# A change to a kernel

A Trainium2 kernel in raw Bass. Each change is traced through the code before it is run; then its result is given, and at the end why.

## The inputs

From the reference program:

~~~python
D_MODEL = 1024
BATCH = 1
SEQ = 512
DEPTH = 2
DEC_BATCH = 8
DEC_SEQ = 4
PAST_LEN = 512
PAGE_SIZE = 128
N_EVEN = (DEPTH + 1) // 2
N_ODD = DEPTH // 2
SSM_HEADS = 16
SSM_HEAD_DIM = 64
D_SSM = SSM_HEADS * SSM_HEAD_DIM
SSM_GROUPS = 2
D_STATE = 128
SSD_CONV = 4
SSD_CHUNK = 128
CONV_DIM = D_SSM + 2 * SSM_GROUPS * D_STATE
ATT_HEADS = 16
ATT_HEAD_DIM = 64
D_ATT = ATT_HEADS * ATT_HEAD_DIM
Q_BLOCK = 128
SB_SCALE = ATT_HEAD_DIM ** -0.5
SB_BIAS_INIT = -6.0
_S0 = D_SSM
_S1 = _S0 + CONV_DIM
_S2 = _S1 + SSM_HEADS
_S3 = _S2 + D_ATT
_S4 = _S3 + D_ATT
SPLIT_EVEN = (_S0, _S1, _S2, _S3, _S4)
IN_EVEN = _S4 + D_ATT
D_SC = D_MODEL
SC_WIDTH = 3
N_EXPERT_GROUPS = 4
EXPERTS_PER_GROUP = 8
N_EXPERTS = N_EXPERT_GROUPS * EXPERTS_PER_GROUP
TOP_K = 2
D_EXPERT = 256
RMS_EPS = 1e-6
kernel_name = "hybrid_ssd_stickbreak_shortconv_hmoe_step"
~~~

The reference program's inputs, by name, type and shape:

~~~text
x_prompt: float32 [1, 512, 1024]
x_sample: float32 [8, 4, 1024]
c_prompt: float32 [1, 1024]
c_sample: float32 [8, 1024]
state_ssm: float32 [1, 8, 16, 64, 128]
state_ssd_conv: float32 [1, 8, 3, 1536]
cache_k: float32 [1, 40, 128, 16, 64]
cache_v: float32 [1, 40, 128, 16, 64]
page_table: int32 [8, 4]
state_short_conv: float32 [1, 8, 2, 1024]
ada_w: float32 [2, 1024, 6144]
ada_b: float32 [2, 6144]
ln_mix_g: float32 [2, 1024]
ln_ffn_g: float32 [2, 1024]
mix_w_in: float32 [1, 1024, 5648]
mix_w_out: float32 [1, 2048, 1024]
ssd_conv_w: float32 [1, 4, 1536]
ssd_conv_b: float32 [1, 1536]
ssd_dt_bias: float32 [1, 16]
ssd_a_log: float32 [1, 16]
ssd_d: float32 [1, 16]
ssd_norm_g: float32 [1, 1024]
sb_bias: float32 [1, 16]
sc_w_in: float32 [1, 1024, 3072]
sc_conv_w: float32 [1, 3, 1024]
sc_w_out: float32 [1, 1024, 1024]
moe_w_group: float32 [2, 1024, 4]
moe_b_group: float32 [2, 4]
moe_w_router: float32 [2, 1024, 32]
moe_b_router: float32 [2, 32]
moe_w_gate: float32 [2, 32, 1024, 256]
moe_w_up: float32 [2, 32, 1024, 256]
moe_w_down: float32 [2, 32, 256, 1024]
final_g: float32 [1024]
~~~

## The kernel

This version passes the check below. Parts that the changes do not touch are left out, as marked.

~~~python
from contextlib import ExitStack
import concourse.bass as bass
from concourse import mybir
F32 = mybir.dt.float32
F32R = mybir.dt.float32r
I32 = mybir.dt.int32
ALU = mybir.AluOpType
ACT = mybir.ActivationFunctionType
AX_X = mybir.AxisListType.X
P = 128
D = 1024
KT = D // P
TP = 512
NB, NQ = 8, 4
TS = NB * NQ
# ... lines 16 to 22 left out
XT = 12
# ... lines 24 to 26 left out
CAP = 64
OVB = -(-((2 * T - 1) // CAP) // 4) * 4
# ... lines 29 to 41 left out
class Chain:
    def __init__(self, eng, sem):
        self.eng, self.sem, self.n = eng, sem, 0
# ... lines 45 to 54 left out
class Trunk:
    def __init__(self, nc, ctx, io):
        self.nc, self.ctx, self.io = nc, ctx, io
        self.phase_sems = []
        self.offset = {}
        sb = self.sb
        self.xT = sb("xT", [P, KT, T])
        self.hT = sb("hT", [P, KT, T])
        self.mod = sb("mod", [P, 96, NC9])
        self.small = sb("small", [P, N_SMALL])
        self.ident = sb("ident", [P, P])
        self.ones = sb("ones", [P, P])
        self.neg_ones = sb("neg_ones", [P, P])
        self.neg_tri = sb("neg_tri", [P, P])
        self.tri_le = sb("tri_le", [P, P])
        self.tri_lt = sb("tri_lt", [P, P])
        self.same = sb("same", [TS, TS])
        self.tri_same = sb("tri_same", [TS, TS])
        self.member = sb("member", [TS, NB])
        self.hT_r = self.split_view("hT", [P, KT, T])
        self.acc = self.sb("acc", [P, T])
        self.w_ready = [self.sem(f"w_ready{b}") for b in range(2)]
        self.w_hi = [self.sem(f"w_hi{b}") for b in range(2)]
        self.w_lo = [self.sem(f"w_lo{b}") for b in range(2)]
        self.mm_done = [[self.sem(f"mm_done{b}{t}") for t in range(2)] for b in range(2)]
        self.ps_free = [[self.sem(f"ps_free{b}{t}") for t in range(2)] for b in range(2)]
        self.phase_sems = []
        self.rounds = 0
    def sb(self, name, shape, dt=F32, ctx=None):
        self.offset[name] = -(-self.nc.sbuf_base // 32) * 32
        return (ctx or self.ctx).enter_context(self.nc.sbuf_tensor(name, shape, dt))
# ... lines 86 to 89 left out
    def sem(self, name):
        one = self.nc.alloc_semaphore(name=name)
        self.phase_sems.append(one)
        return one
# ... lines 94 to 104 left out
    nc, io = k.nc, k.io
# ... lines 106 to 156 left out
class Part:
    def __init__(self, w, steps, products, take, scalar_takes_all=False, beside=None):
        self.source = w
        self.w, self.rounds, self.products, self.take = w.rearrange("(k p) n -> p k n", p=P), steps // 2, products, take
        self.scalar_takes_all, self.beside = scalar_takes_all, beside
def feature_products(nc, x_hi, x_lo, kt):
    def products(hi, lo, t, ps):
        for h in range(2):
            cols = slice(h * HALF, (h + 1) * HALF)
            for j in range(kt):
                f = slice(t * P, (t + 1) * P)
                for n, (w, x) in enumerate(((hi, x_hi), (hi, x_lo), (lo, x_hi))):
                    last = nc.tensor.matmul(ps[:, h, 0:HALF], w[:, j, f], x(j)[:, cols],
                                            start=(j == 0 and n == 0), stop=(j == kt - 1 and n == 2))
# ... lines 171 to 186 stand in the diff
    def aim(self, w):
        self.first, self.ahead = w.rearrange("(k p) n -> p k n", p=P), False
    def load(self, sp):
        for b in range(2):
            sp.dma_start(self.raw[b][:, :, :], self.first[:, :, b * 256:(b + 1) * 256]).then_inc(self.k.w_ready[b], 16)
    def split_first(self, pool):
        k = self.k
        self.ahead = True
        pool.wait_ge(k.w_ready[0], 16 * (k.rounds + 1))
        k.nc.gpsimd.tensor_copy(self.hi[0][:, :, :], self.raw[0][:, :, :]).then_inc(k.w_hi[0], 1)
        pool.wait_ge(k.w_hi[0], k.rounds + 1)
        k.nc.gpsimd.tensor_tensor(self.lo[0][:, :, :], self.raw[0][:, :, :], self.hi[0][:, :, :], ALU.subtract)\
         .then_inc(k.w_lo[0], 1)
        pool.wait_ge(k.w_lo[0], k.rounds + 1)
class HeldSlot:
    def __init__(self, k, w_z, w_x, at):
        self.k = k
        self.w_z, self.first = (w.rearrange("(k p) n -> p k n", p=P) for w in (w_z, w_x))
        view = lambda name, dt, offset: k.nc.alloc_sbuf_tensor_at(name, [P, KT, 256], dt, offset=offset)
        self.raw, self.lo, self.hi = [view("held_w", F32, at)], [view("held_w_r", F32R, at)], [
            view("held_hi", F32R, at + 8192)]
        self.ready, self.upper, self.lower, self.used, self.kept = (
            k.sem("zp_" + n) for n in ("ready", "upper", "lower", "used", "kept"))
    def load(self, sp, n):
        if n:
            sp.wait_ge(self.used, 4 * n)
        if n < 4:
            sp.dma_start(self.raw[0][:, :, :], self.w_z[:, :, n * 256:(n + 1) * 256]).then_inc(self.ready, 16)
        else:
            sp.dma_start(self.raw[0][:, :, :], self.first[:, :, 0:256]).then_inc(self.k.w_ready[0], 16)
    def high(self, act, n):
        k = self.k
        if n < 4:
            act.wait_ge(self.ready, 16 * (n + 1))
            k.nc.scalar.activation(self.hi[0][:, :, :], self.raw[0][:, :, :], ACT.Copy).then_inc(self.upper, 1)
        else:
            act.wait_ge(k.w_ready[0], 16 * (k.rounds + 1))
            k.nc.scalar.activation(self.hi[0][:, :, :], self.raw[0][:, :, :], ACT.Copy).then_inc(k.w_hi[0], 1)
    def low(self, dve, n):
# ... lines 226 to 232 left out
    def products(self, pe, n, ps, h_hi, h_lo):
        nc = self.k.nc
        pe.wait_ge(self.lower, n + 1)
        for t in range(2):
            f = slice(t * P, (t + 1) * P)
            for h in range(2):
                cols = slice(h * HALF, (h + 1) * HALF)
                u = 4 * n + 2 * t + h
                if u >= 2:
                    pe.wait_ge(self.kept, u - 1)
# ... lines 243 to 247 left out
    def keep(self, act, n, ps, zs):
        for t in range(2):
            for h in range(2):
                act.wait_ge(self.used, 4 * n + 2 * t + h + 1)
                self.k.nc.scalar.activation(zs[:, 2 * n + t, h * HALF:(h + 1) * HALF], ps[h][:, 0:HALF], ACT.Copy)\
                    .then_inc(self.kept, 1)
# ... lines 254 to 258 left out
        self.ahead = True
class Begun:
    def __init__(self, k, name):
        self.k, self.stack = k, ExitStack()
        self.ps = [[k.ps(f"{name}_ps{b}{t}", [P, 2, 512], self.stack) for t in range(2)] for b in range(2)]
    def products(self, pe, slots, x_hi, x_lo, low, count):
# ... lines 265 to 268 left out
        for j in range(KT):
            pe.wait_ge(low, count(j))
# ... lines 271 to 280 left out
def phase_project(k, name, kt, parts, slots=None, next_w=None, begun=None):
    nc = k.nc
    base = k.rounds
    with ExitStack() as ctx:
        slots = slots or Slots(k, name, kt, parts[0].source, ctx)
        raw, lo, hi = slots.raw, slots.lo, slots.hi
# ... lines 287 to 311 left out
        with nc.Block() as block:
            @block.sync
            def _(sp):
# ... lines 315 to 318 left out
                for n, part in enumerate(parts):
                    a = 1 if n == 0 else 0
                    if part.rounds - a > 0:
                        with sp.Fori(0, part.rounds - a) as i:
                            for b in range(2):
                                sp.wait_ge(k.mm_done[b][1], i + (firsts[n] + a))
                                sp.dma_start(raw[b][:, :, :], part.w[:, :, bass.ds(i * 512 + (a * 512 + b * 256), 256)])\
                                  .then_inc(k.w_ready[b], 16)
                if next_w is not None:
                    slots.aim(next_w)
                    slots.ahead = True
                    for b in range(2):
                        sp.wait_ge(k.mm_done[b][1], k.rounds)
                        sp.dma_start(raw[b][:, :, :], slots.first[:, :, b * 256:(b + 1) * 256]).then_inc(k.w_ready[b], 16)
# ... lines 333 to 342 left out
            def _(dve):
                def low(b, r):
# ... lines 345 to 364 left out
            def _(act):
                def high(b, r):
                    act.wait_ge(k.w_ready[b], r * 16)
                    nc.scalar.activation(hi[b][:, :, :], raw[b][:, :, :], ACT.Copy).then_inc(k.w_hi[b], 1)
# ... lines 369 to 386 left out
def copies_to(nc, dst, first=0, pad=0):
    def at(tile):
# ... lines 389 to 391 left out
class AdaWeights:
    COLS = 2048
    def __init__(self, k, name, parts, slots, ctx, at=None):
        self.k, self.parts, self.slots = k, parts, slots
        if at is None:
            self.w = k.sb(f"{name}_w", [P, slots, self.COLS], ctx=ctx)
            self.rows = k.sb(f"{name}_rows", [P, 512], ctx=ctx)
        else:
            self.w = k.nc.alloc_sbuf_tensor_at(f"{name}_w", [P, slots, self.COLS], F32, offset=at)
            self.rows = k.nc.alloc_sbuf_tensor_at(f"{name}_rows", [P, 512], F32, offset=at + slots * self.COLS * 4)
        self.ready = [k.sem(f"{name}_ready{j}") for j in range(slots)]
        self.used, self.copied, self.turned, self.out, self.folded = (
            k.sem(f"{name}_{n}") for n in ("used", "copied", "turned", "out", "folded"))
    def load(self, sp, part, j):
        layer, third = self.parts[part]
        slot = (part * KT + j) % self.slots
        sp.dma_start(self.w[:, slot, :], self.k.io["ada_w"][layer][j * P:(j + 1) * P,
                                                                  third * self.COLS:(third + 1) * self.COLS])\
          .then_inc(self.ready[slot], 16)
# ... lines 411 to 441 left out
def phase_start(k, ada, h_hi, slots, begun):
# ... lines 443 to 446 left out
    with ExitStack() as ctx:
# ... lines 448 to 452 left out
        with nc.Block() as block:
# ... lines 454 to 480 left out
            def _(act):
# ... lines 482 to 489 left out
                nc.scalar.activation(ada.rows[:, :], ps, ACT.Copy).then_inc(ada.copied, 1)
                act.wait_ge(k.w_ready[0], 16 * (k.rounds + 1))
                nc.scalar.activation(slots.hi[0][:, :, :], slots.raw[0][:, :, :], ACT.Copy).then_inc(k.w_hi[0], 1)
                for j in range(KT):
                    act.wait_ge(s["scaled"], j + 1)
                    nc.scalar.activation(h_hi[:, j, 0:TP], k.hT[:, j, 0:TP], ACT.Identity,
                                         bias=k.mod[:, shift0 + j, 0:1]).then_inc(s["high"], 1)
                    if j == 1:
                        act.wait_ge(s["samples"], 1)
                        nc.scalar.activation(h_hi[:, 0:KT, TP:T], k.hT[:, :, TP:T], ACT.Copy).then_inc(s["high"], 1)
                act.wait_ge(k.w_ready[1], 16 * (k.rounds + 1))
                nc.scalar.activation(slots.hi[1][:, :, :], slots.raw[1][:, :, :], ACT.Copy).then_inc(k.w_hi[1], 1)
            @block.vector
            def _(dve):
# ... lines 504 to 524 left out
                def low(j):
                    dve.wait_ge(s["high"], j + 1 if j < 2 else j + 2)
                    V.scalar_tensor_tensor(out=k.hT_r[:, j, 0:TP], in0=k.hT[:, j, 0:TP], scalar=k.mod[:, shift0 + j, 0:1],
                                           in1=h_hi[:, j, 0:TP], op0=ALU.add, op1=ALU.subtract).then_inc(s["low"], 1)
# ... lines 529 to 540 left out
                dve.wait_ge(s["high"], 3)
                V.tensor_tensor(k.hT_r[:, :, TP:T], k.hT[:, :, TP:T], h_hi[:, 0:KT, TP:T], ALU.subtract).then_inc(s["low"], 1)
# ... lines 543 to 550 left out
                dve.wait_ge(s["low"], KT + 1)
    slots.ahead = True
def phase_qkv(k, vtok, h_hi, slots, begun):
    nc = k.nc
    def scaled(first, scale):
        at = lambda tile: by_half(k.qk[:, bass.ds(tile + first, 1), :].rearrange("p a t -> p (a t)"))
# ... lines 557 to 576 left out
def phase_attention_prompt(k, vtok, mixT, qn, kn, ada):
# ... lines 578 to 590 left out
    kept, stored = k.sem("qk_kept"), k.sem("kv_stored")
    def at(step):
        return step // 4, 3 - step % 4
    with ExitStack() as ctx:
# ... lines 595 to 615 left out
        with nc.Block() as block:
            @block.sync
            def _(sp):
                stores = [(k.io["kT"], k.kT)] + [(k.io["v"][a:a + m, :], vtok[0:m, i, :])
                                                 for i, (a, m) in enumerate(TOK)]
                for m in range(len(ada.parts) * KT):
                    if m >= ada.slots:
                        sp.wait_ge(ada.used, m - ada.slots + 1)
                        if stores:
                            sp.dma_start(*stores.pop()).then_inc(stored, 16)
                    ada.load(sp, m // KT, m % KT)
                sp.wait_ge(stored, 16 * (1 + TT))
# ... lines 628 to 682 left out
            def _(dve):
# ... lines 684 to 696 left out
                def low(step):
# ... lines 698 to 724 left out
            def _(act):
# ... lines 726 to 747 left out
                nc.scalar.activation(neg_tri_r[:, :], k.neg_tri[:, :], ACT.Copy).then_inc(s["signs"], 1)
                nc.scalar.activation(neg_ones_r[:, :], k.neg_ones[:, :], ACT.Copy).then_inc(s["signs"], 1)
# ... lines 750 to 756 left out
                for dst, src in ((qn, k.qT), (kn, k.kT)):
                    nc.scalar.activation(dst[:, :, :, :], src[:, :, TP:T].rearrange("p k (b q) -> p k b q", q=NQ),
                                         ACT.Copy).then_inc(kept, 1)
                act.wait_ge(kept, 2)
# ... lines 761 to 776 left out
def phase_attention_sample(k, mixT, qn, kn, zs, h_hi, held):
# ... lines 778 to 791 left out
    with ExitStack() as ctx:
# ... lines 793 to 816 left out
        with nc.Block() as block:
# ... lines 818 to 1000 left out
            def _(act):
# ... lines 1002 to 1022 left out
                for t in range(ROUNDS):
# ... lines 1024 to 1030 left out
                    nc.scalar.activation(wT[:, t % 2, :, :], tr_ps[:, :, :], ACT.Copy).then_inc(s["wt"], 1)
# ... lines 1032 to 1037 left out
def phase_ssd_project(k, xc, zs, dt_tok, h_hi, held):
    nc, io = k.nc, k.io
    loaded, kept_done, stored, own_d, mult, conv, sample = (
        k.sem("cv_" + n) for n in ("loaded", "kept", "stored", "own_d", "mult", "conv", "sample"))
# ... lines 1042 to 1045 left out
    with ExitStack() as ctx:
        held.second(ctx)
        raw = k.sb("cv_raw", [P, XT, 3 + T], ctx=ctx)
        raw_s = k.sb("cv_raws", [P, XT, NB, 3 + NQ], ctx=ctx)
        tmp = k.sb("cv_tmp", [P, XT, NB, NQ], ctx=ctx)
        kept = k.sb("cv_kept", [P, XT, 3 + TS], ctx=ctx)
# ... lines 1052 to 1060 left out
        def begin(sp):
            sp.dma_start(held.raw[1][:, :, :], held.first[:, :, 256:512]).then_inc(k.w_ready[1], 16)
# ... lines 1063 to 1097 left out
        def silu(act, step):
            act.wait_ge(conv, 6 * (step + 1))
            for i in (2 * step, 2 * step + 1):
                nc.scalar.activation(xc[:, i, 0:TP], xc[:, i, 0:TP], ACT.Silu, bias=k.col("conv_b", i)).then_inc(act_done, 1)
        def conv_scalar(act, step):
            if step:
                first_tap(act, step - 1)
            if step < 4:
                for i in (2 * step, 2 * step + 1):
                    nc.scalar.activation(zs[:, i, :], zs[:, i, :], ACT.Silu).then_inc(act_done, 1)
# ... lines 1108 to 1116 left out
        with nc.Block() as block:
            @block.sync
            def _(sp):
                sp.dma_start(k.xT[:, :, :], io["xT"].rearrange("(k p) t -> p k t", p=P)).then_inc(stored, 16)
                sp.wait_ge(kept_done, 2)
                sp.dma_start(io["conv_out"], kept[:, :, :]).then_inc(stored, 16)
                sp.wait_ge(stored, 32)
# ... lines 1124 to 1138 left out
            def _(dve):
# ... lines 1140 to 1148 left out
                V.tensor_copy(kept[:, :, 0:3], raw[:, :, TP:TP + 3]).then_inc(kept_done, 1)
                V.tensor_copy(kept[:, :, 3:3 + TS], raw[:, :, 3 + TP:3 + T]).then_inc(kept_done, 1)
# ... lines 1151 to 1156 left out
                own.step(V.tensor_scalar(dt_tok[:, :, :], u[:, :, :], 0.0, None, ALU.max))
# ... lines 1158 to 1178 left out
                own.step(V.tensor_tensor(dt_tok[:, :, :], dt_tok[:, :, :], w1[:, :, :], ALU.add))
            @block.scalar
            def _(act):
                first_tap(act, STEPS - 1)
                for step in (STEPS - 2, STEPS - 1):
                    silu(act, step)
                act.wait_ge(sample, 1)
                nc.scalar.activation(xc[:, :, TP:T], xc[:, :, TP:T], ACT.Silu).then_inc(act_done, 1)
                nc.scalar.preload_act_table_set("natural_log_exp_and_others")
                act.wait_ge(u_done, 1)
                nc.scalar.activation(u[:, :, :], u[:, :, :], ACT.Exp).then_inc(l_done, 1)
# ... lines 1190 to 1196 stand in the diff
    N = len(UNITS)
    POS = {u: i for i, u in enumerate(UNITS)}
    SAMPLE = POS[4, 0]
    ROUNDS = NB // 2
    GROUPS = ((0, 4), (4, 8), (8, 10))
    PREPARE = {0: [(1, 0)], 1: [(1, 1)], 2: [(1, 2)], 3: [(1, 3)],
               4: [(2, 0)], 5: [(2, 1), (4, 0)], 6: [(2, 2), (4, 1)], 7: [(2, 3), (4, 2), (4, 3)],
# ... lines 1204 to 1208 left out
    for step in range(N):
# ... lines 1210 to 1219 left out
    names = ("made", "tr", "trc", "dA", "ac_mm", "aexp", "own_d", "xdt", "xw", "cb", "cbc", "mat", "mat4", "sums",
             "e", "decx", "m", "cs", "y", "yo", "sload", "stored", "bm", "skip4", "decayed", "oc", "masked", "own_p",
# ... lines 1222 to 1225 left out
    with ExitStack() as ctx:
        x_tok = nc.alloc_sbuf_tensor_at("x_tok", [P, 2, D], F32, offset=k.offset["hold"])
        b_tok = k.sb("b_tok", [P, 2, 2 * NS], ctx=ctx)
        xdt = nc.alloc_sbuf_tensor_at("xdt", [P, 2, D], F32, offset=k.offset["hold"] + 8192)
        x4 = nc.alloc_sbuf_tensor_at("x4", [TS, D], F32, offset=k.offset["hT"])
        xd4 = nc.alloc_sbuf_tensor_at("xd4", [TS, D], F32, offset=k.offset["hT"] + 4096)
        bm = nc.alloc_sbuf_tensor_at("bm", [TS, NB, 2 * NS], F32, offset=k.offset["hT"] + 8192)
        zeros = nc.alloc_sbuf_tensor_at("ss_zeros", [P, 256], F32, offset=k.offset["hT"] + 16384)
        b4 = nc.alloc_sbuf_tensor_at("b4", [TS, 2 * NS], F32, offset=k.offset["qn"])
# ... lines 1235 to 1248 left out
        e4 = nc.alloc_sbuf_tensor_at("e4", [P, NB, H, NQ], F32, offset=k.offset["acc"])
        om = k.sb("ss_om", [P, 8, HD], ctx=ctx)
        oc = k.sb("ss_oc", [P, ROUNDS, 2, HD], ctx=ctx)
        skip4 = nc.alloc_sbuf_tensor_at("skip4", [P, KT, TS], F32, offset=k.offset["kn"])
        st = k.sb("st", [P, 2, D], ctx=ctx)
        sst = k.sb("sst", [P, NB, D], ctx=ctx)
# ... lines 1255 to 1272 left out
        with nc.Block() as block:
            @block.sync
            def _(sp):
                sp.dma_start(sst[:, :, :], io["ssm_state"]).then_inc(s["sload"], 16)
                sp.wait_ge(s["zeroed"], 1)
                for i in range(NE * CAP, NBLK * CAP, P):
                    sp.dma_start(k.y_rows[i:i + P, :].rearrange("p (c f) -> p c f", c=4),
                                 zeros[:, :].unsqueeze(1).to_broadcast([P, 4, 256])).then_inc(s["stored"], 16)
                for g in range(2):
                    sp.wait_ge(emptied[g], bank_no["chunk", 3] + 1)
                sp.dma_start(io["ssm_p"], st[:, 1, :]).then_inc(s["stored"], 16)
# ... lines 1284 to 1291 stand in the diff
                pe.wait_ge(s["dA"], 2)
                for c in range(4):
                    nc.tensor.matmul(ac_ps[:, c * H:(c + 1) * H], tri_gt[:, :], dA[:, c, :], start=True, stop=True)
                nc.tensor.matmul(ac_ps[0:TS, 64:80], gt_same[:, :], dA[0:TS, 4, :], start=True, stop=True)
                nc.tensor.matmul(ac_ps[:, 80:144], k.ones[:, :], dA[:, 0:4, :], start=True, stop=True)
                nc.tensor.matmul(ac_ps[:, 160:288], k.ones[0:TS, :], dAm[:, :, :], start=True, stop=True)\
                  .then_inc(s["ac_mm"], 1)
                def turn(c, part):
# ... lines 1300 to 1303 left out
                    for i in range(g0, g1):
                        last = nc.tensor.transpose(tr_ps[0:n, (i - g0) * P:(i - g0 + 1) * P], xc[:, i, a:a + n],
                                                   k.ident[:, :])
                    last.then_inc(s["tr"], 1)
                    if part == 2:
# ... lines 1309 to 1312 left out
                        for g in range(2):
                            last = nc.tensor.matmul(ac_ps[0:n, 256 + g * P:256 + g * P + n], xc[:, 8 + g, a:a + n],
                                                    xc[:, 10 + g, a:a + n], start=True, stop=True)
# ... lines 1316 to 1332 left out
                def outputs(i):
# ... lines 1334 to 1346 left out
                    pe.wait_ge(s["cs"], i + 1)
# ... lines 1348 to 1368 left out
                def sample_sums(t):
                    if t == 0:
                        pe.wait_ge(s["cs"], SAMPLE + 1)
# ... lines 1372 to 1413 left out
            def _(dve):
# ... lines 1415 to 1522 left out
                def update(b):
                    dve.wait_ge(s["decayed"], b + 1)
                    for g in range(2):
                        f = slice(g * 512, (g + 1) * 512)
                        dve.wait_ge(filled[g], bank_no["update", b] + 1)
                        V.tensor_tensor(sst[:, b, f], sst[:, b, f], st_ps[g][:, :], ALU.add).then_inc(emptied[g], 1)
# ... lines 1529 to 1551 left out
                dve.wait_ge(s["yo"], N)
            @block.scalar
            def _(act):
                nc.scalar.activation(neg_a[:, :], k.small[:, COLS["a_log"][0]:COLS["a_log"][1]], ACT.Exp)\
                  .then_inc(s["aexp"], 1)
                def keep(c, part):
# ... lines 1558 to 1565 left out
                    nc.scalar.activation(dst, tr_ps[0:n, 0:(g1 - g0) * P], ACT.Copy).then_inc(s["trc"], 1)
# ... lines 1567 to 1574 left out
                def exponentials(i):
# ... lines 1576 to 1578 left out
                    if i == SAMPLE + 3:
                        act.wait_ge(s["cs"], SAMPLE + 1)
# ... lines 1581 to 1604 left out
                act.wait_ge(s["decx"], N)
                act.wait_ge(s["cs"], N)
                act.wait_ge(s["cb"], len(cb_no))
                for j in range(4):
                    nc.scalar.activation(hi_late[:, 8 + j, :], mixT[:, KT + j, :], ACT.Copy).then_inc(s["upper"], 1)
                act.wait_ge(s["upper"], 4)
            @block.gpsimd
            def _(pool):
# ... lines 1613 to 1619 left out
                def with_c(i):
# ... lines 1621 to 1623 left out
                    if c == 4:
                        by_row = e_t[:, i % 3, :].rearrange("p (h b q) -> p h b q", h=H, b=NB)
                        for g in range(2):
                            hh = slice(8 * g, 8 * g + 8)
                            w = xc[:, 10 + g, a:a + n].rearrange("p (b q) -> p b q", q=NQ).unsqueeze(1)
                            ins = nc.gpsimd.tensor_tensor(e4[:, :, hh, :].rearrange("p b h q -> p h b q"), by_row[:, hh, :, :],
                                                          w.to_broadcast([P, 8, NB, NQ]), ALU.mult)
                            if g:
                                ins.then_inc(s["cs"], 1)
# ... lines 1633 to 1637 left out
                    w = xc[:, 10 + q // 2, a:a + n].unsqueeze(1).to_broadcast([P, 4, n])
                    nc.gpsimd.tensor_tensor(e, e, w, ALU.mult).then_inc(s["cs"], 1)
                for i in range(N):
# ... lines 1641 to 1645 left out
                    if i == 5:
                        d_skip = k.col("d_skip", 0, KT).unsqueeze(2).to_broadcast([P, KT, TS])
                        nc.gpsimd.tensor_tensor(skip4[:, :, :], xc[:, 0:KT, TP:T], d_skip, ALU.mult)\
                          .then_inc(s["skip4"], 1)
                    if i == 7:
                        pool.wait_ge(s["trc"], turn_no[4, 2] + 1)
                        nc.gpsimd.tensor_tensor(bm[:, :, :], b4[:, :].unsqueeze(1).to_broadcast([TS, NB, 2 * NS]),
                                                k.member[:, :].unsqueeze(2).to_broadcast([TS, NB, 2 * NS]), ALU.mult)\
                          .then_inc(s["bm"], 1)
                    for b in DECAY_AT.get(i, ()):
                        pool.wait_ge(filled[(b // 2) % 2], bank_no["sums", b // 2] + 1)
                        nc.gpsimd.tensor_tensor(by_head(sst[:, b, :]), by_head(sst[:, b, :]),
# ... lines 1658 to 1680 stand in the diff
        for i, (a, m) in enumerate(TOK):
            for g in range(2):
                last = nc.tensor.matmul(self.stat[0:m, 2 * i + g:2 * i + g + 1], self.xc[:, 4 * g, a:a + m],
                                        k.ones[:, 0:1], start=True, stop=True, skip_group_check=True)
        last.then_inc(self.mean, 1)
    def spread_out(self, pe):
        k, nc = self.k, self.k.nc
# ... lines 1688 to 1692 left out
                                        k.ident[0:m, 0:m], start=True, stop=True, skip_group_check=True)
        last.then_inc(self.spread, 1)
    def first_block(self, pe, ps, x_hi, x_lo, base):
        k, nc = self.k, self.k.nc
        hi, lo = self.slots.hi[0], self.slots.lo[0]
        upper, lower = range(KT, 2 * KT), range(KT)
        def add(t, tiles, w, x, start=False, stop=False):
# ... lines 1700 to 1710 stand in the diff
        self.statistics(pe)
        pe.wait_ge(k.ps_free[0][1], base + 1)
        add(1, upper, hi, x_hi, start=True)
        self.spread_out(pe)
        pe.wait_ge(self.lo_half, 1)
        for t in range(2):
            add(t, upper, lo, x_hi)
        pe.wait_ge(self.turn_low, KT)
# ... lines 1719 to 1721 left out
        pe.wait_ge(self.high, KT)
# ... lines 1723 to 1727 left out
        pe.wait_ge(self.low, KT)
        for t in range(2):
            add(t, lower, hi, x_lo, stop=True).then_inc(k.mm_done[0][t], 1)
    def vector_part(self, dve, x_hi):
        k, V = self.k, self.k.nc.vector
        mixT, xc, hi, lo, raw = self.mixT, self.xc, self.slots.hi, self.slots.lo, self.slots.raw
        def add(j):
            if j % 4:
# ... lines 1736 to 1738 left out
                V.tensor_tensor(xc[:, j // 4 * 4, :], xc[:, j // 4 * 4, :], xc[:, j, :], ALU.add).then_inc(self.added, 1)
        def attention_low(j):
            if j >= 4:
                dve.wait_ge(self.turn_high, j - 3)
            V.tensor_tensor(self.mix_r[:, KT + j, :], mixT[:, KT + j, :], x_hi(KT + j), ALU.subtract)\
             .then_inc(self.turn_low, 1)
        for j in range(KT):
            V.tensor_tensor(mixT[:, j, :], mixT[:, j, :], self.zs[:, j, :], ALU.mult).then_inc(self.gated, 1)
# ... lines 1747 to 1749 left out
        half = slice(KT, 2 * KT)
        dve.wait_ge(self.hi_half, 1)
        V.tensor_tensor(lo[0][:, half, :], raw[0][:, half, :], hi[0][:, half, :], ALU.subtract).then_inc(self.lo_half, 1)
# ... lines 1753 to 1767 left out
        for j in range(KT):
            V.scalar_tensor_tensor(out=mixT[:, j, :], in0=mixT[:, j, :], scalar=k.col("norm_g", j),
                                   in1=self.bc[j // 4][:, 0:T], op0=ALU.mult, op1=ALU.mult).then_inc(self.scaled, 1)
        half = slice(0, KT)
        dve.wait_ge(k.w_hi[0], k.out_base + 1)
        V.tensor_tensor(lo[0][:, half, :], raw[0][:, half, :], hi[0][:, half, :], ALU.subtract).then_inc(k.w_lo[0], 1)
        for j in range(KT):
            dve.wait_ge(self.high, j + 1)
            V.tensor_tensor(self.mix_r[:, j, :], mixT[:, j, :], x_hi(j), ALU.subtract).then_inc(self.low, 1)
    def scalar_part(self, act, x_hi):
        k, nc = self.k, self.k.nc
        hi, raw = self.slots.hi, self.slots.raw
        for j in range(KT):
            act.wait_ge(self.gated, j + 1)
# ... lines 1782 to 1790 stand in the diff
        n = 2 * TT - 2
        act.wait_ge(self.eps, 2)
        nc.scalar.activation(self.rs[:, 0:n], self.rs[:, 0:n], ACT.Sqrt).then_inc(self.root, 1)
        nc.scalar.activation(self.rs[0:TS, n:n + 2], self.rs[0:TS, n:n + 2], ACT.Sqrt).then_inc(self.root, 1)
        for j in range(KT):
            act.wait_ge(self.scaled, j + 1)
            nc.scalar.activation(x_hi(j), self.mixT[:, j, :], ACT.Copy).then_inc(self.high, 1)
def phase_out_project(k, name, kt, x_hi, x_lo, layer, chunk, slots, lead=None):
# ... lines 1799 to 1804 left out
    raw, lo, hi = slots.raw, slots.lo, slots.hi
    own_d, summed, squared, added = (k.sem(f"{name}_{n}") for n in ("own", "summed", "squared", "added"))
    with ExitStack() as ctx:
# ... lines 1808 to 1810 left out
        products = feature_products(nc, x_hi, x_lo, kt)
        if lead:
            lead.place(ctx, ps[1])
        with nc.Block() as block:
            @block.sync
            def _(sp):
                if lead:
                    lead.load(sp)
                elif not slots.ahead:
                    slots.load(sp)
                for n in range(2, BLOCKS):
                    b = n % 2
                    sp.wait_ge(k.mm_done[b][1], base + n // 2)
                    sp.dma_start(raw[b][:, :, :], slots.first[:, :, n * 256:(n + 1) * 256]).then_inc(k.w_ready[b], 16)
                if lead:
                    lead.stores(sp)
            @block.tensor
            def _(pe):
                if lead:
                    lead.first_block(pe, ps[0], x_hi, x_lo, base)
                for n in range(1 if lead else 0, BLOCKS):
# ... lines 1832 to 1837 left out
            def _(dve):
                own = Chain(dve, own_d)
                V = nc.vector
                def low(n):
# ... lines 1842 to 1881 left out
            def _(act):
                nc.scalar.preload_act_table_set("sqrt_and_others")
                def high(n):
                    b = n % 2
                    act.wait_ge(k.w_ready[b], 16 * (base + n // 2 + 1))
                    nc.scalar.activation(hi[b][:, :, :], raw[b][:, :, :], ACT.Copy).then_inc(k.w_hi[b], 1)
# ... lines 1888 to 1902 left out
class Norm:
    def __init__(self, k, name, layer, chunk, ctx, stat_ps, bc_ps):
        self.k, self.layer, self.chunk = k, layer, chunk
        self.rs = k.sb(f"{name}_rs", [P, TT], ctx=ctx)
        self.stat_ps, self.bc_ps = stat_ps, bc_ps
        self.mean, self.eps, self.root, self.rstd, self.spread, self.scaled, self.shifted, self.own_s = (
            k.sem(f"{name}_{n}") for n in ("mean", "eps", "root", "rstd", "spread", "scaled", "shifted", "own"))
        self.sample = k.sem(f"{name}_sample")
# ... lines 1911 to 1953 left out
def phase_short_conv(k, gT, h_hi, buf, slots, next_w, begun):
    nc, io = k.nc, k.io
    own_d, kept_done, mult, conv, cu = (k.sem("sc_" + n) for n in ("own", "kept", "mult", "conv", "cu"))
    with ExitStack() as ctx:
# ... lines 1958 to 1960 left out
        kept = k.sb("sc_kept", [P, KT, 2 + TS], ctx=ctx)
# ... lines 1962 to 1968 left out
        half = ConvHalf(k, gT, proj, upper_lower, kept, kept_done, slots)
        def conv_vector(dve, step):
            if step == 0:
# ... lines 1972 to 1985 left out
                nc.vector.tensor_copy(kept[:, :, 0:2], cur[:, :, TP:TP + 2]).then_inc(kept_done, 1)
                nc.vector.tensor_copy(kept[:, :, 2:2 + TS], new).then_inc(kept_done, 1)
# ... lines 1988 to 2010 left out
        def conv_scalar(act, step):
            if step == 0:
                act.wait_ge(cu, KT + 1)
            for j in range(PER * step, PER * (step + 1)):
                nc.scalar.activation(gT[:, j, 0:TP], cur[:, j, 0:TP], ACT.Copy, scale=k.col("sc_w", j)).then_inc(mult, 1)
# ... lines 2016 to 2024 left out
        half.last = PER * (STEPS - 1)
        phase_out_project(k, "out1", KT, half.hi, half.lo, 1, 2, slots, half)
class ConvHalf:
    def __init__(self, k, gT, proj, upper_lower, kept, kept_done, slots):
        self.k, self.gT, self.proj, self.parts, self.kept, self.kept_done = k, gT, proj, upper_lower, kept, kept_done
        self.slots = slots
        self.gated, self.high, self.low, self.stored = (k.sem("sc_" + n) for n in ("gated", "high", "low", "stored"))
# ... lines 2032 to 2039 left out
    def lower(self, dve, a, z):
        for j in range(a, z):
            dve.wait_ge(self.high, j + 1)
            self.k.nc.vector.tensor_tensor(self.lo(j), self.gT[:, j, :], self.hi(j), ALU.subtract).then_inc(self.low, 1)
    def upper(self, act, a, z):
        for j in range(a, z):
            act.wait_ge(self.gated, j + 1)
            self.k.nc.scalar.activation(self.hi(j), self.gT[:, j, :], ACT.Copy).then_inc(self.high, 1)
    def place(self, ctx, ps):
        return
    def load(self, sp):
        sp.wait_ge(self.kept_done, 2)
        sp.dma_start(self.k.io["sc_out"], self.kept[:, :, :]).then_inc(self.stored, 16)
    def stores(self, sp):
        sp.wait_ge(self.stored, 16)
    def first_block(self, pe, ps, x_hi, x_lo, base):
        k, nc = self.k, self.k.nc
        hi, lo = self.slots.hi[0], self.slots.lo[0]
        pe.wait_ge(k.w_lo[0], base + 1)
        for tiles in (range(0, self.last), range(self.last, KT)):
            pe.wait_ge(self.low, tiles[-1] + 1)
# ... lines 2061 to 2078 left out
class Routing:
    def __init__(self, k, ctx, layer):
        self.layer = layer
        self.tok = k.sb(f"route{layer}_tok", [CAP, NBLK], I32, ctx=ctx)
        self.slot = k.sb(f"route{layer}_slot", [P, 2, TT], I32, ctx=ctx)
        self.weight = k.sb(f"route{layer}_weight", [P, 2, TT], ctx=ctx)
        self.more = k.sb(f"route{layer}_more", [1, 1 + OVB], I32, ctx=ctx)
        self.w = k.sb(f"route{layer}_w", [P, KT, 36], ctx=ctx)
        self.w_ready = k.sem(f"route{layer}_w_ready")
    def load(self, k, sp):
        sp.dma_start(self.w[:, :, :], k.io["w_route"][self.layer].rearrange("(k p) n -> p k n", p=P))\
          .then_inc(self.w_ready, 16)
def phase_route(k, layer, r, ahead):
    nc, io = k.nc, k.io
# ... lines 2093 to 2096 left out
    stored = [k.sem(f"{nm}stored{i}") for i in range(TT)]
    with ExitStack() as ctx:
        sb = lambda n, shape, dt=F32: k.sb(nm + n, shape, dt, ctx=ctx)
# ... lines 2100 to 2136 left out
        with nc.Block() as block:
# ... lines 2138 to 2155 left out
            def _(pe):
                norm.statistics(pe)
                pe.wait_ge(r.w_ready, 16)
# ... lines 2159 to 2205 left out
            def _(act):
                norm.root_of(act)
                nc.scalar.activation(tri_r[:, :], k.tri_lt[:, :], ACT.Copy).then_inc(s["mats"], 1)
                nc.scalar.activation(ones_r[:, :], k.ones[:, :], ACT.Copy).then_inc(s["mats"], 1)
# ... lines 2210 to 2212 left out
                def keep_rows(i):
                    m = TOK[i][1]
                    a = TOK[i][0]
                    for n in range(2):
                        act.wait_ge(s["tr"], 2 * i + n + 1)
                        if i == 4 and n == 0:
                            act.wait_ge(stored[0], 16)
# ... lines 2220 to 2222 left out
                    act.dma_start(k.h_rows[a:a + m, :], rows[0:m, i % 4, :]).then_inc(stored[i], 16)
                act.wait_ge(s["lt"], 1)
                nc.scalar.activation(lgT[0:36, :], lt_ps[0:36, 0:256 + TS], ACT.Copy).then_inc(s["ltc"], 1)
                nc.scalar.activation(lgT[64:100, 0:256], lt_ps[64:100, 0:256], ACT.Copy).then_inc(s["ltc"], 1)
# ... lines 2227 to 2349 left out
class Experts:
    SLOTS = 6
    def __init__(self, k, layer, ctx):
        self.k, self.layer = k, layer
        self.gu = [k.sb(f"ex{layer}_gu{b}", [P, 2, KT, DE], ctx=ctx) for b in range(self.SLOTS - 1)]
        self.gu.append(k.nc.alloc_sbuf_tensor_at(f"ex{layer}_gu_h", [P, 2, KT, DE], F32, offset=k.offset["hT"]))
        self.dn = [k.sb(f"ex{layer}_dn{b}", [P, 2, D], ctx=ctx) for b in range(self.SLOTS)]
        self.gu_ready = [k.sem(f"ex{layer}_gu_ready{b}") for b in range(self.SLOTS)]
        self.dn_ready = [k.sem(f"ex{layer}_dn_ready{b}") for b in range(self.SLOTS)]
# ... lines 2359 to 2376 left out
def phase_experts(k, layer, r, ex):
    nc, io = k.nc, k.io
    nm = f"ex{layer}_"
    S, MORE = ex.SLOTS, 4
    with ExitStack() as ctx:
        sb = lambda n, shape, dt=F32: k.sb(nm + n, shape, dt, ctx=ctx)
# ... lines 2383 to 2476 left out
        def scalar_main(act):
            def keep_result(n):
# ... lines 2479 to 2482 left out
                nc.scalar.activation(yo[p][:, :], y_ps[p][:, :], ACT.Copy).then_inc(done["yo"], 1)
# ... lines 2484 to 2497 left out
        def block_programs(pass_name, rounds, first, load_slot, w_ready):
# ... lines 2499 to 2518 left out
            def tensor_program(pe):
                with pe.Fori(0, rounds) as i:
                    for b in range(MORE):
# ... lines 2522 to 2527 left out
                        pe.wait_ge(w_ready[b], i * 48 + 48)
# ... lines 2529 to 2554 left out
            def scalar_program(act):
# ... lines 2556 to 2558 left out
                with act.Fori(0, rounds) as i:
                    for b in range(MORE):
# ... lines 2561 to 2565 left out
                        nc.scalar.activation(yo[p][:, :], y_ps[p][:, :], ACT.Copy).then_inc(sems["yo"], 1)
# ... lines 2567 to 2617 left out
def phase_combine(k, layer, r, h_hi=None, slots=None, buf=None, begun=None):
# ... lines 2619 to 2627 left out
    with ExitStack() as ctx:
# ... lines 2629 to 2642 left out
        with nc.Block() as block:
            @block.sync
            def _(sp):
                if slots:
                    slots.load(sp)
                    sp.dma_start(buf[:, :, :, :], k.io["sc_state"]).then_inc(s["stored"], 16)
                    sp.wait_ge(s["stored"], 16)
                if final:
                    out = k.io["yT"].rearrange("(k p) t -> p k t", p=P)
                    for j in range(KT):
                        sp.wait_ge(s["scaled"], j + 1)
                        sp.dma_start(out[:, j, :], k.hT[:, j, :]).then_inc(s["stored"], 16)
                    sp.wait_ge(s["stored"], 16 * KT)
            @block.gpsimd
            def _(pool):
                for t, (a, m) in enumerate(TOK):
                    for i in range(2):
                        nc.gpsimd.indirect_dma_start(out=y[0:m, t, i, :], out_offset=None, in_=k.y_rows,
                                                     in_offset=bass.IndirectOffsetOnAxis(ap=r.slot[0:m, i, t:t + 1],
                                                                                         axis=0),
                                                     bounds_check=NBLK * CAP - 1, oob_is_err=False).then_inc(gathered[t], 16)
# ... lines 2664 to 2702 left out
            def _(act):
                nc.scalar.preload_act_table_set("sqrt_and_others")
                if slots:
                    for b in range(2):
                        act.wait_ge(k.w_ready[b], 16 * (k.rounds + 1))
                        nc.scalar.activation(slots.hi[b][:, :, :], slots.raw[b][:, :, :], ACT.Copy).then_inc(k.w_hi[b], 1)
# ... lines 2709 to 2725 left out
                if not final:
                    for j in range(KT):
                        act.wait_ge(s["scaled"], j + 1)
                        nc.scalar.activation(h_hi[:, j, 0:TP], k.hT[:, j, 0:TP], ACT.Identity,
                                             bias=k.mod[:, shift0 + j, 0:1]).then_inc(s["high"], 1)
                        if j == 1:
                            act.wait_ge(s["samples"], 1)
                            nc.scalar.activation(h_hi[:, :, TP:T], k.hT[:, :, TP:T], ACT.Copy).then_inc(s["high"], 1)
            @block.vector
            def _(dve):
# ... lines 2736 to 2788 left out
                def low(j):
                    dve.wait_ge(s["high"], j + 1 if j < 2 else j + 2)
                    V.scalar_tensor_tensor(out=k.hT_r[:, j, 0:TP], in0=k.hT[:, j, 0:TP], scalar=k.mod[:, shift0 + j, 0:1],
                                           in1=h_hi[:, j, 0:TP], op0=ALU.add, op1=ALU.subtract).then_inc(s["low"], 1)
# ... lines 2793 to 2802 left out
                dve.wait_ge(s["high"], 3)
                V.tensor_tensor(k.hT_r[:, :, TP:T], k.hT[:, :, TP:T], h_hi[:, :, TP:T], ALU.subtract).then_inc(s["low"], 1)
                for j in range(KT):
# ... lines 2806 to 2808 left out
                    low(j)
                dve.wait_ge(s["low"], KT + 1)
        if slots:
            slots.ahead = True
def moe(k, layer, ctx):
    r = Routing(k, ctx, layer)
    with ExitStack() as c:
        ex = Experts(k, layer, c)
        def ahead(sp, rows_read, count):
            r.load(k, sp)
            ex.load_ahead(sp, rows_read, count)
        phase_route(k, layer, r, ahead)
# ... lines 2821 to 2823 left out
def build(nc, io):
    with ExitStack() as ctx:
        k = Trunk(nc, ctx, io)
        k.h_rows = nc.dram_tensor("h_rows", (T, D), F32).ap()
        k.y_rows = nc.dram_tensor("y_rows", (NBLK * CAP, D), F32).ap()
        k.cT = k.sb("cT_sb", [P, KT, 32])
        with ExitStack() as c0:
            mixT = k.sb("mixT", [P, 2 * KT, T], ctx=c0)
            mix_r = k.split_view("mixT", [P, 2 * KT, T])
            h_hi = mix_r
            qn = k.sb("qn", [P, KT, NB, NQ], ctx=c0)
            kn = k.sb("kn", [P, KT, NB, NQ], ctx=c0)
            with ExitStack() as c:
# ... lines 2837 to 2839 left out
                with ExitStack() as cw:
                    ada = AdaWeights(k, "ada", [(0, 0)], 6, cw, k.offset["qk"])
                    phase_constants(k, ada)
                    slots = Slots(k, "qkv", KT, io["mix_w_in"][:, 2576:3600], cw)
# ... lines 2844 to 2846 left out
                with ExitStack() as cw:
                    rest = [(0, 1), (0, 2), (1, 0), (1, 1), (1, 2)]
                    phase_attention_prompt(k, vtok, mixT, qn, kn, AdaWeights(k, "ada_rest", rest, 3, cw))
            with ExitStack() as cs:
                zs = k.sb("zs", [P, KT, T], ctx=cs)
                k.sb("hold", [P, 2 * KT, 256], ctx=cs)
                held = HeldSlot(k, io["mix_w_in"][:, 0:1024], io["mix_w_in"][:, 1024:2560], k.offset["hold"])
                phase_attention_sample(k, mixT, qn, kn, zs, h_hi, held)
                k.recycle()
                xc = k.sb("xc", [P, XT, T], ctx=cs)
# ... lines 2857 to 2866 stand in the diff
            r = moe(k, 0, c)
            gT = k.sb("gT", [P, KT, T], ctx=c)
            slots = Slots(k, "sc", KT, io["sc_w_in"][:, D:3 * D], c)
            with ExitStack() as c1:
                h_hi = k.sb("h_hi", [P, KT, T], F32R, ctx=c1)
                buf = k.sb("sc_buf", [P, KT, NB, 2], ctx=c1)
                begun = Begun(k, "sc")
# ... lines 2874 to 2878 left out
def kernel(x_prompt, x_sample, c_prompt, c_sample, state_ssm, state_ssd_conv, cache_k, cache_v, page_table,
           state_short_conv, ada_w, ada_b, ln_mix_g, ln_ffn_g, mix_w_in, mix_w_out, ssd_conv_w, ssd_conv_b,
# ... lines 2881 to 2894 left out
    before = (np.arange(NQ)[None] < p % NQ).astype(np.float32)
# ... lines 2896 to 2923 left out
    io = {n: nc.dram_tensor("in_" + n, a.shape, mybir.dt.from_np(a.dtype), kind="ExternalInput").ap()
          for n, a in inputs.items()}
    io.update({n: nc.dram_tensor("out_" + n, shape, F32, kind="ExternalOutput").ap() for n, shape in outputs.items()})
# ... lines 2927 to 2941 left out
~~~

## The check

Each version is built for the chip and then run in the instruction-level simulator with its race detector on. The run must end, and the outputs must be finite and agree with the reference within bounds. A version can fail by a data race, a semaphore race, a deadlock, NaN or inf, wrong values, a read of memory that it has not written, or a refusal by the build. The simulator fills memory that was never written with NaN and refuses most reads of bytes that still belong to an earlier tile.

## Change 1, to the kernel above

~~~diff
--- before.py
+++ after.py
@@ -171,16 +171,15 @@
         return last
     return products
 class Slots:
-    def __init__(self, k, name, kt, w, ctx, held_at=None):
+    def __init__(self, k, name, kt, w, ctx, ahead=None):
         self.k = k
         self.aim(w)
         names = [f"{name}_w{b}" for b in range(2)]
-        if held_at is None:
+        if ahead is None:
             self.raw = [k.sb(n, [P, kt, 256], ctx=ctx) for n in names]
         else:
-            k.offset[names[0]] = held_at
-            self.raw = [k.nc.alloc_sbuf_tensor_at(names[0], [P, kt, 256], F32, offset=held_at),
-                        k.sb(names[1], [P, kt, 256], ctx=ctx)]
+            k.offset[names[0]] = ahead.at
+            self.raw = [ahead.raw, k.sb(names[1], [P, kt, 256], ctx=ctx)]
         self.lo = [k.split_view(n, [P, kt, 256]) for n in names]
         self.hi = [k.sb(f"{name}_hi{b}", [P, kt, 256], F32R, ctx=ctx) for b in range(2)]
     begin = None
@@ -1190,7 +1189,16 @@
                 act.wait_ge(u_done, 2)
                 nc.scalar.activation(dt_ln[:, :, :], w1[:, :, :], ACT.Ln).then_inc(l_done, 1)
                 act.wait_ge(act_done, XT + KT + 1)
-def phase_ssd(k, xc, hi_late, mixT, dt_tok):
+class OutAhead:
+    KEPT = 3
+    def __init__(self, k, w, at):
+        self.k, self.w = k, w.rearrange("(k p) n -> p k n", p=P)
+        self.at, self.raw = at, k.nc.alloc_sbuf_tensor_at("out_ahead", [P, 2 * KT, 256], F32, offset=at)
+        self.w_half, self.late = k.sem("oa_w_half"), k.sem("oa_late")
+    def load(self, sp):
+        sp.dma_start(self.raw[:, KT:2 * KT, :], self.w[:, KT:2 * KT, 0:256]).then_inc(self.w_half, 16)
+        sp.dma_start(self.raw[:, 0:KT, :], self.w[:, 0:KT, 0:256]).then_inc(self.k.w_ready[0], 16)
+def phase_ssd(k, xc, hi_late, mixT, dt_tok, out_ahead):
     nc, io = k.nc, k.io
     UNITS = [(0, q) for q in range(4)] + [(1, q) for q in range(4)] + [(4, 0)]
     UNITS += [(2, q) for q in range(4)] + [(3, q) for q in range(4)]
@@ -1284,8 +1292,12 @@
                 for b in range(NB):
                     for g in range(2):
                         sp.wait_ge(emptied[g], bank_no["update", b] + 1)
-                    sp.dma_start(io["ssm_s"][:, b, :], sst[:, b, :]).then_inc(s["stored"], 16)
-                sp.wait_ge(s["stored"], 16 * (1 + NB + OVB * CAP // P))
+                    kept = b >= NB - out_ahead.KEPT
+                    sp.dma_start(io["ssm_s"][:, b, :], sst[:, b, :]).then_inc(out_ahead.late if kept else s["stored"], 16)
+                    if b == NB - 3:
+                        sp.wait_ge(s["y"], N)
+                        out_ahead.load(sp)
+                sp.wait_ge(s["stored"], 16 * (1 + NB - out_ahead.KEPT + OVB * CAP // P))
             @block.tensor
             def _(pe):
                 pe.wait_ge(s["made"], 4)
@@ -1658,23 +1670,22 @@
                                                 cds[:, b, :].unsqueeze(2).to_broadcast([P, H, HD]), ALU.mult)\
                           .then_inc(s["decayed"], 1)
 class GatedHalf:
-    def __init__(self, k, zs, mixT, mix_r, hi_gated, xc, slots):
+    def __init__(self, k, zs, mixT, mix_r, hi_gated, xc, slots, ahead):
+        self.ahead, self.w_half = ahead, ahead.w_half
         self.k, self.zs, self.mixT, self.mix_r, self.hi, self.xc, self.slots = k, zs, mixT, mix_r, hi_gated, xc, slots
         (self.gated, self.squared, self.added, self.mean, self.eps, self.root, self.rstd, self.spread, self.scaled,
-         self.high, self.low, self.turn_low, self.turn_high, self.w_half, self.hi_half, self.lo_half) = (
+         self.high, self.low, self.turn_low, self.turn_high, self.hi_half, self.lo_half) = (
             k.sem("gn_" + n) for n in ("gated", "squared", "added", "mean", "eps", "root", "rstd", "spread", "scaled",
-                                       "high", "low", "turn_low", "turn_high", "w_half", "hi_half", "lo_half"))
+                                       "high", "low", "turn_low", "turn_high", "hi_half", "lo_half"))
     def place(self, ctx, ps):
         self.rs = self.k.sb("gn_rs", [P, 2 * TT], ctx=ctx)
         self.bc = [t.rearrange("p a b -> p (a b)") for t in ps]
         self.stat = self.bc[0][:, T:T + 2 * TT]
     def load(self, sp):
         raw, w = self.slots.raw, self.slots.first
-        sp.dma_start(raw[0][:, KT:2 * KT, :], w[:, KT:2 * KT, 0:256]).then_inc(self.w_half, 16)
-        sp.dma_start(raw[0][:, 0:KT, :], w[:, 0:KT, 0:256]).then_inc(self.k.w_ready[0], 16)
         sp.dma_start(raw[1][:, :, :], w[:, :, 256:512]).then_inc(self.k.w_ready[1], 16)
     def stores(self, sp):
-        return
+        sp.wait_ge(self.ahead.late, 16 * self.ahead.KEPT)
     def statistics(self, pe):
         k, nc = self.k, self.k.nc
         pe.wait_ge(self.added, 6)
@@ -1700,11 +1711,12 @@
             f = slice(t * P, (t + 1) * P)
             for h in range(2):
                 for j in tiles:
+                    if t == h == 0 and start and j >= KT + 4:
+                        pe.wait_ge(self.turn_high, j - KT - 3)
                     last = nc.tensor.matmul(ps[t][:, h, 0:HALF], w[:, j, f], x(j)[:, h * HALF:(h + 1) * HALF],
                                             start=start and j == tiles[0], stop=stop and j == tiles[-1],
                                             skip_group_check=True)
             return last
-        pe.wait_ge(self.turn_high, 4)
         pe.wait_ge(self.hi_half, 1)
         pe.wait_ge(k.ps_free[0][0], base + 1)
         add(0, upper, hi, x_hi, start=True)
@@ -1782,9 +1794,10 @@
             nc.scalar.activation(self.xc[:, j, :], self.mixT[:, j, :], ACT.Square).then_inc(self.squared, 1)
             if j < 4:
                 nc.scalar.activation(x_hi(KT + 4 + j), self.mixT[:, KT + 4 + j, :], ACT.Copy).then_inc(self.turn_high, 1)
-        act.wait_ge(self.w_half, 16)
-        half = slice(KT, 2 * KT)
-        nc.scalar.activation(hi[0][:, half, :], raw[0][:, half, :], ACT.Copy).then_inc(self.hi_half, 1)
+            if j == 1:
+                act.wait_ge(self.w_half, 16)
+                half = slice(KT, 2 * KT)
+                nc.scalar.activation(hi[0][:, half, :], raw[0][:, half, :], ACT.Copy).then_inc(self.hi_half, 1)
         act.wait_ge(k.w_ready[0], 16 * (k.out_base + 1))
         half = slice(0, KT)
         nc.scalar.activation(hi[0][:, half, :], raw[0][:, half, :], ACT.Copy).then_inc(k.w_hi[0], 1)
@@ -2857,10 +2870,11 @@
                 hi_gated = k.split_view("xc", [P, XT, T])
                 dt_tok = k.sb("dt_tok", [P, TT, H], ctx=cs)
                 phase_ssd_project(k, xc, zs, dt_tok, h_hi, held)
-                phase_ssd(k, xc, hi_gated, mixT, dt_tok)
+                out_ahead = OutAhead(k, io["mix_w_out"], k.offset["hold"])
+                phase_ssd(k, xc, hi_gated, mixT, dt_tok, out_ahead)
                 mix_hi = lambda j: hi_gated[:, j, :] if j < KT + 4 else k.hT_r[:, j - KT, :]
-                slots = Slots(k, "out0", 2 * KT, io["mix_w_out"], cs, k.offset["hold"])
-                lead = GatedHalf(k, zs, mixT, mix_r, hi_gated, xc, slots)
+                slots = Slots(k, "out0", 2 * KT, io["mix_w_out"], cs, out_ahead)
+                lead = GatedHalf(k, zs, mixT, mix_r, hi_gated, xc, slots, out_ahead)
                 phase_out_project(k, "out0", 2 * KT, mix_hi, lambda j: mix_r[:, j, :], 0, 2, slots, lead)
         k.recycle()
         with ExitStack() as c:
~~~

### Trace

1. Hunks in order.
   - `Slots`: `held_at` becomes `ahead`. `raw[0]` is now `ahead.raw`, and `k.offset[names[0]]` is `ahead.at`.
   - `OutAhead`: a [P, 16, 256] F32 tensor at `hold`, semaphores `oa_w_half` and `oa_late`, and a two-DMA `load`.
   - `phase_ssd` sync: the last three `ssm_s` stores count on `late`. After b = 5 comes a wait on `s["y"]` and `load`. The final `stored` wait shrinks.
   - `GatedHalf`: `w_half` comes from `ahead`, `load` keeps only `raw[1]`, and `stores` waits on `late`.
   - `first_block`: the single `turn_high` wait moves into the matmul loop.
   - `scalar_part`: the upper-half weight copy moves to after j = 1.
   - `build`: creates `out_ahead` and passes it on.

2. Size and names. `hold` is [P, 2 * KT, 256], so 16 * 256 * 4 = 16384 bytes per partition. `out_ahead` has the same shape at the same offset and fits exactly. `split_view("out0_w0", ...)` relies on `k.offset[names[0]]`, which is set before `self.lo` is built. `lo[0]` therefore still lies over `raw[0]`. The raw bytes are written by the two DMAs under the very tensor the ACT copies read. This closes.

3. Do the early DMAs hit live data? `raw[:, KT:2*KT]` is bytes 8192 to 16384 of `hold`, which is `xdt`. `raw[:, 0:KT]` is bytes 0 to 8192, which is `x_tok`. `x4`, `xd4`, `bm` and `zeros` are in `hT`; `b4` is in `qn`; neither is touched.
   - SP first passes `sp.wait_ge(emptied[g], bank_no["chunk", 3] + 1)` for both g, so the last chunk-state product has been computed and drained. Whatever fed that product from `xdt` has finished.
   - It then passes `emptied` for updates 0 to 5 and `sp.wait_ge(s["y"], N)`.
   - By its name, and beside `s["cs"]`, `s["decx"]` and `s["yo"]`, which are all waited to N, `y` counts one per unit. The last unit (3, 3) is the last reader of `xdt` for outputs.
   - `x_tok` is the source of `xdt`, so a finished product on `xdt` implies that this read of it has ended; its other readers are in left-out lines.
   - The increment of `y` and the makers of `xdt` and `xw` are in left-out lines, so this rests on the printed waits. Nothing printed reads `x_tok` or `xdt` after that point; the sample skip reads `xc`.

4. Can the new SP wait deadlock? PE, DVE, ACT and Pool would have to need something SP does later. SP's remaining work is the stores for b = 6 and 7, the load and the closing wait. No printed line of another engine in `phase_ssd` waits on `stored`, `late`, `w_half` or `w_ready`. DVE itself ends with `dve.wait_ge(s["yo"], N)`, so the outputs must reach N, and no printed line has them wait for this remaining work of SP.

5. Counting `stored`. Increments of 16 come from the zero fills, OVB * CAP / P of them, since `NE * CAP` to `NBLK * CAP` is the overflow span. One comes from `ssm_p` and five from b = 0 to 4. The wait is 16 * (1 + 8 - 3 + OVB * CAP // P), which is exact. For b = 5, 6, 7, `kept = b >= 5` holds and `late` reaches 48. `stores` waits 16 * 3 = 48. Both waits need the full totals, so no partial DMA increments satisfy them. The DMA page of the Trainium skill asks for just that: only the full increment says that the data landed.

6. `w_ready[0]`. The increment moves from the out-project block to the end of `phase_ssd`. Both consumers, ACT in `scalar_part` and DVE through `w_hi[0]`, wait for `16 * (k.out_base + 1)`, as before. No printed wait in `phase_ssd` uses `w_ready[0]`. `k.recycle()` stands before `xc` and after the whole `c0` scope, so the new semaphores and this count are not cleared between producer and consumer. `phase_project` with `next_w` also leaves a weight DMA running past its block, so the passing design already carries that form.

7. Is any memory of the three late stores overwritten while they still read it? `sst` belongs to the `phase_ssd` context, which closes; `Slots("out0")` then takes the same base after `dt_tok`. It places `raw[1]`, `hi[0]` and `hi[1]`, 16384 bytes each, covering 0 to 49152 from that base.
   - Printed allocations in front of `sst` are `b_tok` 2048, `om` 2048, `oc` 2048 and `st` 8192, together 14336.
   - `sst[:, 5]` begins 20480 further on, at 34816 plus the sizes from lines 1235 to 1248.
   - With nothing there, ACT's `hi[1]` write (32768 to 49152) would overlap the source of a late store.
   - Those lines hold more, though: `e_t` takes at least [P, 3, 512], or 6144, and `dA`, `dAm`, `tri_gt`, `gt_same`, `cds` and the masked matrices `m` must live somewhere. With them, an `m` ring comparable with `e_t` would come near the 14336 needed.
   - The offsets of these and the small buffers of lines 1808 to 1810 are not shown, so this cannot be closed to the byte.
   - Entries 0 to 4, the ones most exposed to the slots, are still waited through `stored`. Keeping only the top three fits a bound drawn for this reuse. No printed line shows an overlap.

8. `raw[1]` in `GatedHalf.load`. It lands at 0 to 16384 from the base. Even with the left-out sizes at zero, entry 5 starts at 34816, so the late stores cannot lie there. Everything else in that range belongs to engines that finished the block.

9. The moved `turn_high` wait. `mix_hi(j)` is `hi_gated[:, j]` for j < 12, and ACT made tiles 8 to 11 in `phase_ssd`, ending with `act.wait_ge(s["upper"], 4)`. For j = 12 the PE waits for 12 - 8 - 3 = 1, for 13 for 2, for 15 for 4. ACT's `x_hi(KT + 4 + j)` increments `turn_high` to j + 1, so tile 12 needs 1 and tile 15 needs 4. The test `t == h == 0 and start` fires on the first upper pass, before any other read of those tiles. Later passes on PE follow the waits in its queue.

10. The moved ACT copy. After j = 1, ACT waits `w_half`, posted by a DMA issued in the previous block, so it depends on no engine here. It then fills `hi[0]` tiles 8 to 15 and increments `hi_half`, and the squares of j = 2 onward continue. No printed line of DVE's `gated` loop waits on `hi_half` itself; its `lo` write over `raw[0]` still follows `dve.wait_ge(self.hi_half, 1)`, so ACT's read comes first. PE waits `hi_half` before `add(0, upper, ...)` and then `turn_high`, both supplied by ACT without a PE dependency. No cycle appears. The lower half still waits `w_ready[0]`.

11. Weighing. Counts, indices and the order on the weight tile hold. The riskiest new accesses are the early DMAs into `hold`, closed by `sp.wait_ge(s["y"], N)` together with the `chunk` 3 wait. Beside them stands the release of `sst` with three stores in flight, whose offsets are partly unseen; a fault there would be a data race between an ACT or DVE write and a DMA read. The printed lines point more to a pass.

Verdict before the run: it passes the check (chance of passing: 73 in 100).

### Result

The version passed the check. It also gave the right result on a Trainium2 chip.

## Why change 1 passed

A near version read memory that it had not written, or went out of bounds:

~~~text
RuntimeError: Attempt to read data for sbuf tensor out0_w0_7663 (id: 113) accessed memory that's potentially conflicting with
  - out_ahead_6588 (line 1197, 
~~~

From that version to this one:

~~~diff
--- before.py
+++ after.py
@@ -172,14 +172,13 @@
     return products
 class Slots:
-    def __init__(self, k, name, kt, w, ctx, held_at=None):
+    def __init__(self, k, name, kt, w, ctx, ahead=None):
         self.k = k
         self.aim(w)
         names = [f"{name}_w{b}" for b in range(2)]
-        if held_at is None:
+        if ahead is None:
             self.raw = [k.sb(n, [P, kt, 256], ctx=ctx) for n in names]
         else:
-            k.offset[names[0]] = held_at
-            self.raw = [k.nc.alloc_sbuf_tensor_at(names[0], [P, kt, 256], F32, offset=held_at),
-                        k.sb(names[1], [P, kt, 256], ctx=ctx)]
+            k.offset[names[0]] = ahead.at
+            self.raw = [ahead.raw, k.sb(names[1], [P, kt, 256], ctx=ctx)]
         self.lo = [k.split_view(n, [P, kt, 256]) for n in names]
         self.hi = [k.sb(f"{name}_hi{b}", [P, kt, 256], F32R, ctx=ctx) for b in range(2)]
@@ -1195,5 +1194,5 @@
     def __init__(self, k, w, at):
         self.k, self.w = k, w.rearrange("(k p) n -> p k n", p=P)
-        self.raw = k.nc.alloc_sbuf_tensor_at("out_ahead", [P, 2 * KT, 256], F32, offset=at)
+        self.at, self.raw = at, k.nc.alloc_sbuf_tensor_at("out_ahead", [P, 2 * KT, 256], F32, offset=at)
         self.w_half, self.late = k.sem("oa_w_half"), k.sem("oa_late")
     def load(self, sp):
@@ -2875,5 +2874,5 @@
                 phase_ssd(k, xc, hi_gated, mixT, dt_tok, out_ahead)
                 mix_hi = lambda j: hi_gated[:, j, :] if j < KT + 4 else k.hT_r[:, j - KT, :]
-                slots = Slots(k, "out0", 2 * KT, io["mix_w_out"], cs, k.offset["hold"])
+                slots = Slots(k, "out0", 2 * KT, io["mix_w_out"], cs, out_ahead)
                 lead = GatedHalf(k, zs, mixT, mix_r, hi_gated, xc, slots, out_ahead)
                 phase_out_project(k, "out0", 2 * KT, mix_hi, lambda j: mix_r[:, j, :], 0, 2, slots, lead)
~~~

The change could most easily have broken at the name under which the weight tile is read. `OutAhead.load` now fills the tile at `k.offset["hold"]` through the tensor `out_ahead`, and `GatedHalf.load` no longer writes `raw[0]`.

The line that keeps this right is `self.raw = [ahead.raw, k.sb(names[1], [P, kt, 256], ctx=ctx)]`: the scalar copy into `hi[0]` and the vector subtraction read the same tensor that the two DMAs wrote.

The near version instead made `out0_w0` with `alloc_sbuf_tensor_at(..., offset=held_at)`. Its address was the same, but nothing had been written under that name. The message names both tensors: a read of `out0_w0_7663` met bytes of `out_ahead_6588`. The rule comes from the message and from the stated check, which refuses most reads of bytes that still belong to an earlier tile.

In the kernel before the change the same allocation was safe, because `GatedHalf.load` wrote `raw[0]` under that name before it was read. By address the near version reads the intended bytes; its chip behaviour is not run.

The order also holds: SP waits for `emptied` of `chunk` 3 and for `s["y"]` to reach N = 17 before it overwrites `x_tok` and `xdt`.

The trace in hindsight. Step 2 decided it: "under the very tensor the ACT copies read" is what the near version lacked. Recounted: `hold` is 16384 bytes; the late wait is 16 * 3 = 48; tiles 12 to 15 wait for 1 to 4.

Step 3 rested on left-out increments of `y` and on a guess that `xdt` is made from `x_tok`. Step 10 leaned on left-out lines after the `gated` product. Step 7 guessed at buffers in front of `sst`: printed sizes give 34816 for entry 5, inside the 32768 to 49152 of `hi[1]`, so 14336 unseen bytes are needed to keep clear of `hi[1]`. The pass reports no race there in the simulator, and the chip gave the right result; the offsets remain unprinted.

To carry over. When a load is moved ahead into a tensor placed at a fixed offset, check that the later readers use that same tensor object, since this simulator refuses most reads through a second name when the bytes were written only under the first. Check too what the early write and any still-running stores overlap.
